# A change to a kernel

A Trainium2 kernel in Tile. Each change is traced through the code before it is run; then its result is given, and at the end why.

## The inputs

From the reference program:

~~~python
D_MODEL = 1024
BATCH = 1
SEQ = 2048
DEPTH = 1
CHUNK = 64
CONV_A_GROUPS = 8
CONV_A_GROUP_DIM = D_MODEL // 16
CONV_A_DIM = CONV_A_GROUPS * CONV_A_GROUP_DIM
CONV_A_WIDTH = 3
DN_HEADS = 4
DN_HEAD_DIM = D_MODEL // 8
DN_DIM = DN_HEADS * DN_HEAD_DIM
DN_CONV_WIDTH = 4
MIX_DIM = CONV_A_DIM + DN_DIM
IN_PROJ_DIM = 3 * CONV_A_DIM + 4 * DN_DIM + 2 * DN_HEADS
N_GROUPS = 4
EXPERTS_PER_GROUP = 8
N_EXPERTS = N_GROUPS * EXPERTS_PER_GROUP
TOP_K = 2
EXPERT_FF = D_MODEL // 2
MOE_BLOCK = 128
EPS = 1e-6
kernel_name = "hybrid_conv_deltanet_hmoe_block"
_drawn_inputs = setup_inputs
def setup_inputs(seed: int = 0) -> dict:
    key = jax.random.key(seed)
    ks = jax.random.split(key, 18)
    f32 = jnp.float32
    def normal(k, shape, scale):
        return jax.random.normal(k, shape, f32) * scale
    def gain(k, shape):
        return 1.0 + 0.05 * jax.random.normal(k, shape, f32)
    dt = jnp.exp(jax.random.uniform(ks[7], (DEPTH, DN_HEADS), f32, math.log(1e-3), math.log(1e-1)))
    return {
        "x": normal(ks[0], (BATCH, SEQ, D_MODEL), 1.0),
        "mix_norm_g": gain(ks[1], (DEPTH, D_MODEL)),
        "w_in": normal(ks[2], (DEPTH, D_MODEL, IN_PROJ_DIM), D_MODEL ** -0.5),
        "conv_a_w": normal(ks[3], (DEPTH, CONV_A_WIDTH, CONV_A_DIM), CONV_A_WIDTH ** -0.5),
        "conv_a_norm_g": gain(ks[4], (DEPTH, CONV_A_DIM)),
        "dn_conv_w": normal(ks[5], (DEPTH, DN_CONV_WIDTH, 3 * DN_DIM), DN_CONV_WIDTH ** -0.5),
        "dn_a_log": jnp.log(jax.random.uniform(ks[6], (DEPTH, DN_HEADS), f32, 1.0, 16.0)),
        "dn_dt_bias": dt + jnp.log(-jnp.expm1(-dt)),
        "dn_norm_g": gain(ks[8], (DEPTH, DN_HEAD_DIM)),
        "w_out": normal(ks[9], (DEPTH, MIX_DIM, D_MODEL), MIX_DIM ** -0.5),
        "ffn_norm_g": gain(ks[10], (DEPTH, D_MODEL)),
        "router_group_w": normal(ks[11], (DEPTH, D_MODEL, N_GROUPS), D_MODEL ** -0.5),
        "router_expert_w": normal(ks[12], (DEPTH, D_MODEL, N_EXPERTS), D_MODEL ** -0.5),
        "w_gate": normal(ks[13], (DEPTH, N_EXPERTS, D_MODEL, EXPERT_FF), D_MODEL ** -0.5),
        "w_up": normal(ks[14], (DEPTH, N_EXPERTS, D_MODEL, EXPERT_FF), D_MODEL ** -0.5),
        "w_down": normal(ks[15], (DEPTH, N_EXPERTS, EXPERT_FF, D_MODEL), EXPERT_FF ** -0.5),
        "final_norm_g": gain(ks[16], (D_MODEL,)),
    }
def setup_inputs(seed=0):
    import zlib
    import numpy as np
    out = dict(_drawn_inputs(seed))
    spreads = {}
    factors = {}
    for name, (base, spread) in spreads.items():
        noise = np.random.default_rng([zlib.crc32(name.encode()), seed]).standard_normal(out[name].shape)
        drawn = base * np.exp(spread * noise) if base else spread * noise
        out[name] = __import__('jax').numpy.asarray(drawn.astype(out[name].dtype))
    for name, factor in factors.items():
        out[name] = (out[name] * factor).astype(out[name].dtype)
    return out
~~~

## The kernel

This version passes the check below. Parts that the changes do not touch are left out, as marked.

~~~python
from contextlib import ExitStack, nullcontext
import concourse.bass as bass
import concourse.tile as tile
from concourse import mybir
from concourse.bass import ds
from concourse._compat import with_exitstack
F32 = mybir.dt.float32
F16 = mybir.dt.float16
BF16 = mybir.dt.bfloat16
I32 = mybir.dt.int32
AF = mybir.ActivationFunctionType
OP = mybir.AluOpType
# ... lines 13 to 15 left out
P = 128
S = 2048
D = 1024
KT = D // P
NT = S // P
NB = 4
TB = S // NB
CB = TB // P
H = 4
EPS = 1e-6
WS = 64.0
NE = 32
FF = 512
def bc(ap, shape):
    return ap.to_broadcast(shape)
@with_exitstack
def hybrid_block(ctx, tc, x, mix_g, w_in, ca_w, ca_g, dn_w, a_log, dt_bias, dn_g, w_out,
# ... lines 33 to 35 left out
    V, A, G, T = nc.vector, nc.scalar, nc.gpsimd, nc.tensor
    consts = ctx.enter_context(tc.tile_pool(name="consts", bufs=1))
    dram = ctx.enter_context(tc.tile_pool(name="dram", bufs=1, space=DRAM))
# ... lines 39 to 44 left out
    V.tensor_scalar(id32, jmp, 0.0, None, op0=OP.is_equal)
    id16 = consts.tile([P, P], F16, name="id16")
    G.tensor_scalar(id16, jmp, 0.0, None, op0=OP.is_equal)
    eps = consts.tile([P, 1], F32, name="eps")
    V.memset(eps, EPS)
    eps2 = consts.tile([P, 1], F32, name="eps2")
    V.memset(eps2, P * EPS * EPS)
    pcol = consts.tile([P, 73], F32, name="pcol")
    gw = consts.tile([P, KT], F32, name="gw")
    ydr = dram.tile([2, KT, P, S], F16, name="ydr")
# ... lines 55 to 71 left out
    def split(hi, lo, src, scale, eng=None):
        A.activation(hi, src, AF.Copy, scale=scale)
        (eng or V).scalar_tensor_tensor(lo, src, scale, hi, op0=OP.mult, op1=OP.subtract)
    def rsqrt(dst, src, scale, add=eps):
        A.activation(dst, src, AF.Ln, bias=add, scale=scale)
        A.activation(dst, dst, AF.Exp, scale=-0.5)
    with ExitStack() as ph1:
        cp = ph1.enter_context(tc.tile_pool(name="cp", bufs=1))
        hTp = ph1.enter_context(tc.tile_pool(name="hTp", bufs=1))
        wstp = ph1.enter_context(tc.tile_pool(name="wstp", bufs=2))
        whlp = ph1.enter_context(tc.tile_pool(name="whlp", bufs=6))
        accp = ph1.enter_context(tc.tile_pool(name="accp", bufs=2, space=PSUM))
        ahalo = cp.tile([P, 2], F32, name="ahalo")
        hT = [hTp.tile([P, 2, KT, TB], F16, name=f"hT{b}") for b in range(NB)]
        w_in_v = w_in[0].rearrange("(k p) c -> p k c", p=P)
        wbs = cp.tile([P, KT, 8], F32, name="wbs")
        wba = cp.tile([P, KT, 2, 8], F16, name="wba")
# ... lines 89 to 95 left out
        def halve_w(st):
            w = whlp.tile([P, 2, KT, P], F16, name="whl")
            split(w[:, 0], w[:, 1], st, WS)
# ... lines 99 to 109 left out
        def slices(g, n):
            for _ in range(n):
# ... lines 112 to 114 left out
        def merge(main, others):
# ... lines 116 to 125 left out
            for g in [main] + [o[0] for o in others]:
                for _ in g or ():
                    pass
        dn = ph1.enter_context(ExitStack())
        if True:
            one = dn.enter_context(tc.tile_pool(name="one", bufs=1))
            lng = dn.enter_context(tc.tile_pool(name="lng", bufs=2))
            two = dn.enter_context(tc.tile_pool(name="two", bufs=2))
            dp = dn.enter_context(tc.tile_pool(name="dp", bufs=3, space=PSUM))
            rp = dn.enter_context(tc.tile_pool(name="rp", bufs=2, space=PSUM))
            op = dn.enter_context(tc.tile_pool(name="op", bufs=1, space=PSUM))
            gmix = one.tile([P, D], F32, name="gmix")
            nc.scalar.dma_start(gmix, mix_g[0:1, :].to_broadcast([P, D]))
# ... lines 139 to 142 left out
            def load_x(b, c):
                pool, tag = ((two, "cv"), (two, "cv"), (two, "raw"), (two, "raw"))[c] if b == 0 else (wstp, "wst")
                xt = pool.tile([P, D], F32, name="xt", tag=tag)
                nc.sync.dma_start(xt, x2[b * TB + c * P:b * TB + (c + 1) * P, :])
                return xt
            def prep(b, xs=None):
                ss = two.tile([P, CB], F32, name="ss")
                for c in range(CB):
                    xt = xs[c] if xs else load_x(b, c)
                    pool, tag = (whlp, "whl") if b else (lng, "kq")
                    hh = pool.tile([P, 2, D], F16, name="hh", tag=tag)
                    A.activation(hh[:, 0], xt, AF.Square, accum_out=ss[:, c:c + 1])
                    (G if b > 1 or b and c % 2 else V).tensor_tensor(xt, xt, gmix, op=OP.mult)
                    rsqrt(ss[:, c:c + 1], ss[:, c:c + 1], 1.0 / D)
                    split(hh[:, 0], hh[:, 1], xt, ss[:, c:c + 1])
                    if b and PSPL:
                        yield 1
                    for i in range(2):
                        pt = dp.tile([P, KT, P], F16, name="d")
                        for k in range(KT):
                            pin(T.transpose(pt[:, k, :], hh[:, i, k * P:(k + 1) * P], id16), b and PPIN)
                        (A.copy if b>1 and i else V.tensor_copy)(hT[b][:, i, :, c * P:(c + 1) * P], pt)
                    yield 1
            gates = {}
            def gate_cols(b):
                pb = dp.tile([P, CB, 2, 8], F32, name="d")
                for c in range(CB):
                    cs = slice(c * P, (c + 1) * P)
# ... lines 171 to 174 left out
                A.activation(t8, pb[:, :, 1, :], AF.Copy, scale=1.0 / WS)
# ... lines 176 to 181 left out
                A.activation(nbeta, nbeta, AF.Exp, scale=-1.0)
# ... lines 183 to 186 left out
                V.tensor_tensor(z[:, 0], ba[:, :, 4:8], bc(dtb[:, None, :], [P, CB, H]), op=OP.add)
                V.tensor_scalar(z[:, 1], z[:, 0], -1.0, None, op0=OP.mult)
                V.tensor_tensor(z[:, 1], z[:, 0], z[:, 1], op=OP.max)
                A.activation(z[:, 1], z[:, 1], AF.Exp, scale=-1.0)
# ... lines 191 to 198 left out
                V.scalar_tensor_tensor(z[:, 0], z[:, 0], -1.0, bc(ea[:, None, :], [P, CB, H]), op0=OP.mult, op1=OP.mult)
# ... lines 200 to 212 left out
                pt = dp.tile([48, P], BF16, name="d")
                pin(T.transpose(pt, g3.rearrange("p a b -> p (a b)"), idb), b and GPIN)
                gr = cp.tile([48, P], BF16, name=f"grow{b}")
                V.tensor_copy(gr, pt)
                gates[b] = (beta, nbeta, nG, eG, gr)
            dscr = dram.tile([H, NB, 2, CB, 8, 16, 16], F32, name="dscr")
            state = {}
            rawprev = {}
            def stage1(h, b, ws, X):
# ... lines 222 to 226 left out
                for i in range(3):
                    acc = X["acc"][i] if i < len(X.get("acc", ())) else (yield from project(ws[i], b))
                    A.activation(raw[:, i, 3:], acc, AF.Copy, scale=1.0 / WS)
# ... lines 230 to 234 left out
                A.activation(zr, acc, AF.Copy, scale=1.0 / WS)
# ... lines 236 to 247 left out
                A.activation(sg[:, :, 0:3], cv, AF.Exp, scale=-1.0)
                A.activation(sg[:, :, 3], zc, AF.Exp, scale=-1.0)
                V.tensor_scalar(sg, sg, 1e18, None, op0=OP.min)
                A.activation(sg, sg, AF.Ln, bias=1.0)
                A.activation(sg, sg, AF.Exp, scale=-1.0)
# ... lines 253 to 257 left out
            def stage2(h, b, X):
# ... lines 259 to 262 left out
                A.activation(q2, qT, AF.Square, scale=P * EPS ** 0.5)
# ... lines 264 to 268 left out
                for c in range(CB):
                    A.activation(junk, pk[:, c], AF.Square, accum_out=kn[:, 0, c:c + 1])
                A.activation(kn[:, 0], kn[:, 0], AF.Ln, bias=eps)
                A.activation(kn[:, 1], kn[:, 0], AF.Exp, scale=-0.5)
                A.activation(kn[:, 2], kn[:, 0], AF.Exp, scale=0.5)
# ... lines 274 to 278 left out
                for c in range(CB):
                    u = c * H + h
                    T.matmul(pG[:, c], bc(sel[:, u:u + 1], [48, P]), grow, start=(c == 0), stop=False,
                             skip_group_check=True)
                eG = one.tile([P, CB, P], F32, name="eG")
                A.activation(eG, pG, AF.Exp)
                T.matmul(pG, idb, bc(mneg[:, None, :], [P, CB, P]), start=False, stop=True, skip_group_check=True)
# ... lines 286 to 291 left out
                G.tensor_tensor(kq, cv[:, :, 0:2], bc(eG[:, :, None, :], [P, CB, 2, P]), op=OP.mult)
                kd = lng.tile([P, CB, P], F32, name="kd")
                V.tensor_tensor(kd, pk, bc(DT[:, :, P - 1:P], [P, CB, P]), op=OP.mult)
# ... lines 295 to 313 left out
                pt = dp.tile([P, CB, P], F32, name="d")
                for c in range(CB):
                    T.transpose(pt[:, c], cv[:, c, 2, :], id32)
                vt = lng.tile([P, CB, P], F32, name="vt")
                V.tensor_tensor(vt, pt, bc(kn[:, 2, :, None], [P, CB, P]), op=OP.mult)
# ... lines 319 to 322 left out
                for i in range(1, 16):
                    q = pr[:, 0:i * i].rearrange("p (m j) -> p m j", m=i)
                    V.tensor_tensor(q, Ts[:, 0:i, 0:i].rearrange("p j m -> p m j"),
                                    bc(fs[:, None, 0:i, i], [32, i, i]), op=OP.mult)
# ... lines 327 to 335 left out
            def stage3(h, b, X):
                q2, eL, kq, kd, E, it, vt, d2, kn, zr = (X[n] for n in ("q2", "eL", "kq", "kd", "E", "it", "vt", "d2",
                                                                       "kn", "zr"))
                for _ in range(S3D):
                    yield 1
                Tm = one.tile([P, CB, P], F32, name="Tm")
                V.tensor_tensor(Tm.rearrange("p c (k m) -> p c k m", m=16),
                                bc(d2[:, :, None, :], [P, CB, 8, 16]), bc(bd[:, None, :, None], [P, CB, 8, 16]),
# ... lines 344 to 351 left out
                V.tensor_tensor(Yz.rearrange("p c (g q w) -> p c g q w", q=2, w=16)[:, :, :, 0],
                                py.rearrange("p c (g w) -> p c g w", w=16),
                                bc(part(lmask, 0)[:, None], [P, CB, 4, 16]), op=OP.mult)
# ... lines 355 to 363 left out
                lo, up = (slice(0, 32), slice(64, 96)), (slice(32, 64), slice(96, 128))
# ... lines 365 to 378 left out
                pt = dp.tile([h2, CB, h2], F32, name="d")
                for c in range(CB):
                    T.transpose(pt[:, c], U[0:h2, c, 0:h2], id32[0:h2, 0:h2])
                V.tensor_copy(Tm[0:h2, :, 0:h2], pt)
# ... lines 383 to 394 left out
                for c in range(CB):
# ... lines 396 to 409 left out
                    if not (b == NB - 1 and c == CB - 1):
# ... lines 411 to 424 left out
                A.activation(osq, po, AF.Square)
# ... lines 426 to 433 left out
            def store_y(m, b, y, pool):
                yh = pool.tile([P, 2, TB], F16, name="yh")
                split(yh[:, 0], yh[:, 1], y, 1.0)
# ... lines 437 to 439 left out
            for h in range(H):
                for b in range(NB):
# ... lines 442 to 452 left out
            def conv_a(m, b, ws):
                acc = yield from project(ws[0], b)
                cs = at("acs", [P, TB])
                A.activation(cs, acc, AF.Copy, scale=1.0 / WS)
# ... lines 457 to 472 left out
                A.activation(osq, cv, AF.Square)
# ... lines 474 to 485 left out
            def main2():
                for m in range(4):
                    nxt = load_ws(wcache.setdefault(H + m + 1, []), cols_a(m + 1) if m < 3 else ())
                    for b in range(NB):
# ... lines 490 to 507 left out
            acc0 = [accp.tile([P, TB], F32, name="acc") for _ in range(2)]
            p0 = prep(0, xs)
            ws = wcache[0] = []
            def tile0(c):
                cs = slice(c * P, (c + 1) * P)
# ... lines 513 to 533 left out
            split(wba[:, :, 0, :], wba[:, :, 1, :], wbs, WS)
# ... lines 535 to 544 left out
            pi, ji, sh = (mtmp[:, q].bitcast(I32) for q in (0, 1, slice(2, 4)))
# ... lines 546 to 556 left out
            V.scalar_tensor_tensor(pf[:, 2, :], pf[:, 1, :], 1.0, pf[:, 0, :], op0=OP.add, op1=OP.is_equal)
# ... lines 558 to 563 left out
            V.tensor_tensor(bd, pf[:, 0, 0:8], pf[:, 1, :].rearrange("p (b i) -> p b i", i=16)[:, :, 0], op=OP.is_equal)
            blocks(6)
            bones = cp.tile([P, P], F32, name="bones")
            V.tensor_tensor(bones, pf[:, 0, :], pf[:, 1, :], op=OP.is_equal)
# ... lines 568 to 585 left out
            for i in range(len(units) + 2):
# ... lines 587 to 591 left out
                if i < NB:
                    others.append((gate_cols(i) if i else gt0, GTN, GTP))
                if i + 1 < NB:
                    others.append((prep(i + 1), PREP[i], PRP))
                if i < len(units) and i % NB == NB - 1:
                    h = i // NB + 1
                    cols = [1536 + 512 * q + P * h for q in range(4)] if h < H else cols_a(0)
                    others.append((load_ws(wcache.setdefault(h, []), cols), len(cols)))
                if i < len(units):
                    merge(main1(i), others)
                else:
                    merge(slices(rest, 32), others)
            dn.close()
            o1 = ctx.enter_context(tc.tile_pool(name="o1", bufs=2, side="right", reuse_waits="tile"))
            o2 = ctx.enter_context(tc.tile_pool(name="o2", bufs=2, side="right", reuse_waits="tile"))
            opj = ctx.enter_context(ExitStack())
            wop = opj.enter_context(tc.tile_pool(name="wop", bufs=1, side="right", reuse_waits="tile"))
            yp = opj.enter_context(tc.tile_pool(name="yp", bufs=2, side="right", reuse_waits="tile"))
            ap = ph1.enter_context(tc.tile_pool(name="ap", bufs=1, reuse_waits="tile"))
            app = ph1.enter_context(tc.tile_pool(name="app", bufs=2, space=PSUM, reuse_waits="tile"))
            where.update({n: (ap, n) for n in ("au", "acv", "osq", "yh")}, pn=(app, "pn"), acs=(ap, "acs2"))
            wo = wop.tile([P, 2, KT, D], F16, name="wo")
            w_out_v = w_out[0].rearrange("(k p) c -> p k c", p=P)
            def load_wo():
                for k in range(KT):
                    st = wstp.tile([P, D], F32, name="wst")
                    nc.sync.dma_start(st, w_out_v[:, k, :])
                    split(wo[:, 0, k], wo[:, 1, k], st, WS)
                    yield 1
            merge(slices(rest, 48), [(load_wo(), KT)])
            for _ in rest:
                pass
    if "y" in dbg:
        nc.sync.dma_start(dbg["y"], ydr)
    if dbg.get("stop") == "y":
        return
    IO = bass.IndirectOffsetOnAxis
    SYNC = mybir.DependencyInfo(mybir.DependencyClass.Sync, mybir.DependencyReason.DATA)
# ... lines 630 to 637 stand in the diff
    acc_d = dram.tile([S, D], F32, name="acc_d")
    h2_d = dram.tile([S, 2 * D], F16, name="h2_d")
    gt_d = dram.tile([S * NE, 1], F32, name="gt_d")
    fl_d = dram.tile([S, 2], F32, name="fl_d")
    rt = ctx.enter_context(tc.tile_pool(name="rt", bufs=1, reuse_waits="tile"))
    moe = ctx.enter_context(ExitStack())
    mw = moe.enter_context(tc.tile_pool(name="mw", bufs=2, reuse_waits="tile"))
    mst = moe.enter_context(tc.tile_pool(name="mst", bufs=5, reuse_waits="tile"))
    stages = [mst]
    psA = moe.enter_context(tc.tile_pool(name="psA", bufs=3, space=PSUM, reuse_waits="tile"))
    psT = moe.enter_context(tc.tile_pool(name="psT", bufs=2, space=PSUM, reuse_waits="tile"))
    psL = moe.enter_context(tc.tile_pool(name="psL", bufs=2, space=PSUM, reuse_waits="tile"))
    psB = moe.enter_context(tc.tile_pool(name="psB", bufs=1, space=PSUM, reuse_waits="tile"))
    W = {}
    lastw = [None]
    nstage = [0]
    def stage(pool=None):
        if pool is None:
            nstage[0] += 1
            pool = stages[nstage[0] % len(stages)]
        return pool.tile([P, D], F32, name="mst")
    def load_part(key, e, i):
        if i < 2:
            if i == 0:
                W[key, 0] = mw.tile([P, 2, KT, 2, FF], F16, name="wgu")
            w = W[key, 0]
            vs = [src[0][ds(e, 1)].rearrange("o (k p) f -> p (o k) f", p=P) for src in (w_gate, w_up)]
            for k in range(i * KT // 2, (i + 1) * KT // 2):
                st = stage().rearrange("p (q f) -> p q f", q=2)
                for q in range(2):
                    lastw[0] = nc.sync.dma_start(st[:, q], vs[q][:, k, :]).ins
                split(w[:, 0, k], w[:, 1, k], st, gw[:, k:k + 1])
                yield 1
        else:
            w = mw.tile([P, 2, FF // P, D], F16, name="wd")
            W[key, 2] = w
            v = w_down[0][ds(e, 1)].rearrange("o (k p) f -> p (o k) f", p=P)
            for k in range(FF // P):
                st = stage()
                lastw[0] = nc.sync.dma_start(st, v[:, k, :]).ins
                split(w[:, 0, k], w[:, 1, k], st, WS)
# ... lines 679 to 681 left out
            yield from load_part(key, e, i)
    OH = rt.tile([P, 2, NT, NE], F16, name="OH")
    Ms = rt.tile([P, NT + 1, NE], F16, name="Ms")
    V.memset(Ms[:, 0], 0.0)
    pos = rt.tile([P, 2, NT], F32, name="pos")
    tok = rt.tile([P, NT], F32, name="tok")
    G.iota(tok, pattern=[[P, NT]], base=-S, channel_multiplier=1, allow_small_or_imprecise_dtypes=True)
    trs = rt.tile([P, P], F16, name="trs")
    V.tensor_scalar(trs, jmp, 0.0, None, op0=OP.is_gt)
    on16 = rt.tile([P, P], F16, name="on16")
    V.memset(on16, 1.0)
    iot = rt.tile([P, max(CAPS)], F32, name="iot")
    G.iota(iot, pattern=[[1, max(CAPS)]], base=0, channel_multiplier=0, allow_small_or_imprecise_dtypes=True)
    mhalf = rt.tile([P, 4], F32, name="mhalf")
    V.memset(mhalf, -0.5)
    pcolf = rt.tile([P, 1], F32, name="pcolf")
    G.iota(pcolf, pattern=[[0, 1]], base=0, channel_multiplier=1, allow_small_or_imprecise_dtypes=True)
    caps = rt.tile([NE, NE], F32, name="caps")
    for r, c in enumerate(CAPS):
        if r == 0 or CAPS[r - 1] != c:
            G.memset(caps[:, r:], float(c))
    dn8 = rt.tile([P, 8], F32, name="dn8")
    V.tensor_scalar(dn8, iot[:, 0:8], -1.0, 16.0, op0=OP.mult, op1=OP.add)
    wrs = o1.tile([P, KT, 36], F32, name="wrs", tag="hx", bufs=1)
    nc.scalar.dma_start(wrs[:, :, 0:4], rg_w[0].rearrange("(k p) c -> p k c", p=P))
    nc.scalar.dma_start(wrs[:, :, 4:36], re_w[0].rearrange("(k p) c -> p k c", p=P))
    wr = rt.tile([P, KT, 2, 36], F16, name="wr")
    for k in range(KT):
        split(wr[:, k, 0, :], wr[:, k, 1, :], wrs[:, k], gw[:, k:k + 1])
    CM = max(CAPS)
    tabT = psB.tile([NE, CM], F32, name="tabT", tag="b")
    tabE = rt.tile([NE, CM], F16, name="tabE")
    tabG = rt.tile([P, NE, 2], I32, name="tabG")
    tabS = rt.tile([P, NE, 2], I32, name="tabS")
    gix = rt.tile([P, NE, 2], I32, name="gix")
    selT = rt.tile([NE, NST], F16, name="selT")
# ... lines 718 to 723 stand in the diff
        m = o2.tile([P, CB, 1], F32, name="fm")
        V.tensor_reduce(m, oh, axis=AX, op=OP.max)
        V.tensor_tensor(oh, oh, bc(m, shape), op=OP.is_equal)
    def route(b):
        ts = slice(b * CB, (b + 1) * CB)
        sh4, sh8, sh32 = [P, CB, 4], [P, CB, 8], [P, CB, 4, 8]
        gl = o2.tile(sh4, F32, name="gl")
        m = o2.tile([P, 6, CB, 1], F32, name="rm")
        L = logits[b]
        V.tensor_reduce(m[:, 0], L[:, :, 0:4], axis=AX, op=OP.max)
        V.tensor_tensor(gl, L[:, :, 0:4], bc(m[:, 0], sh4), op=OP.subtract)
        goh = o2.tile(sh4, F32, name="goh")
        first_of(goh, gl, sh4, 4)
        A.activation(gl, gl, AF.Exp)
        yield 1
        V.tensor_reduce(m[:, 1], gl, axis=AX, op=OP.add)
        el = o2.tile(sh32, F32, name="el", bufs=1)
        V.tensor_tensor(el, L[:, :, 4:36].rearrange("p t (g e) -> p t g e", g=4), bc(goh[:, :, :, None], sh32),
                        op=OP.mult)
        s8 = o2.tile([P, 3, CB, 8], F32, name="s8")
        V.tensor_reduce(s8[:, 0], el.rearrange("p t g e -> p t e g"), axis=AX, op=OP.add)
        V.tensor_reduce(m[:, 2], s8[:, 0], axis=AX, op=OP.max)
        V.tensor_tensor(s8[:, 0], s8[:, 0], bc(m[:, 2], sh8), op=OP.subtract)
        yield 1
        first_of(s8[:, 1], s8[:, 0], sh8, 8)
        V.scalar_tensor_tensor(s8[:, 0], s8[:, 1], -3e38, s8[:, 0], op0=OP.mult, op1=OP.add)
        V.tensor_reduce(m[:, 2], s8[:, 0], axis=AX, op=OP.max)
        V.tensor_tensor(s8[:, 0], s8[:, 0], bc(m[:, 2], sh8), op=OP.subtract)
        yield 1
        first_of(s8[:, 2], s8[:, 0], sh8, 8)
        for k in range(2):
            V.tensor_tensor(OH[:, k, ts].rearrange("p t (g e) -> p t g e", g=4), bc(goh[:, :, :, None], sh32),
                            bc(s8[:, 1 + k, :, None, :], sh32), op=OP.mult)
        yield 1
        M = o2.tile([P, CB, NE], F16, name="M")
        V.tensor_tensor(M, OH[:, 0, ts], OH[:, 1, ts], op=OP.add)
        pp = psL.tile([P, CB, NE], F32, name="pl")
        for c in range(CB):
            t = b * CB + c
            V.tensor_tensor(Ms[:, t + 1], Ms[:, t], M[:, c], op=OP.add)
            T.matmul(pp[:, c], trs, M[:, c], start=True, stop=False)
            T.matmul(pp[:, c], on16, Ms[:, t], start=False, stop=True)
        yield 1
        pq = o2.tile([P, 2, CB, NE], F16, name="pq", bufs=1)
        V.tensor_tensor(pq, OH[:, :, ts], bc(pp[:, None], [P, 2, CB, NE]), op=OP.mult)
        V.tensor_reduce(pos[:, :, ts], pq, axis=AX, op=OP.add)
# ... lines 770 to 789 stand in the diff
        V.tensor_tensor(m[:, 5], m[:, 4], m[:, 2], op=OP.mult)
        gt = o2.tile([P, 2, CB, NE], F32, name="gt", bufs=1)
        for k in range(2):
# ... lines 793 to 798 stand in the diff
        yield 1
    def pick():
        pc = psL.tile([P, NE], F32, name="pl")
        T.matmul(pc, on16, Ms[:, 2 * CB], start=True, stop=True)
        kp = o2.tile([P, NE, 2], F32, name="kp", bufs=1)[:, :, 0]
        V.scalar_tensor_tensor(kp, pc, -float(NE), iot[:, 0:NE], op0=OP.mult, op1=OP.subtract)
        m = o2.tile([P, 1], F32, name="km")
        sel = o2.tile([P, NE], F32, name="sel", bufs=1)
        for e in range(NSP):
            V.tensor_reduce(m, kp, axis=AX, op=OP.max)
            V.tensor_scalar(sel, kp, m, None, op0=OP.is_equal)
            V.scalar_tensor_tensor(kp, sel, -1e6, kp, op0=OP.mult, op1=OP.add)
            jk = o2.tile([P, NE], F32, name="jk32", bufs=1)
            V.scalar_tensor_tensor(jk, iot[:, 0:NE], 1.0, sel, op0=OP.mult, op1=OP.mult, accum_out=sidf[:, e:e + 1])
            if e:
                V.scalar_tensor_tensor(sbig, sel, 1e6 - e, sbig, op0=OP.mult, op1=OP.add)
            else:
                V.tensor_scalar(sbig, sel, 1e6, None, op0=OP.mult)
            yield 1
        V.tensor_copy(sid, sidf[0:1])
        V.tensor_tensor(selT, bc(pcolf[0:NE], [NE, NST]), sidf[0:NE, 0:NST], op=OP.is_equal)
        yield 1
    def entries(w, r, i, src, end, ids):
        gfx = o2.tile([P, NE, 2], F32, name="gfx", tag="kp", bufs=1)
        V.tensor_scalar(tabS[0:w, r, i], src, float(S), None, op0=OP.add)
        V.tensor_scalar(gfx[0:w, r, i], src, float(S), float(end - 1), op0=OP.add, op1=OP.min)
        V.tensor_copy(tabG[0:w, r, i], gfx[0:w, r, i])
        V.scalar_tensor_tensor(gix[0:w, r, i], gfx[0:w, r, i], float(NE), ids, op0=OP.mult, op1=OP.add)
    tiles = {}
    logits = {}
    ybs = {}
    def load_yb(t):
        yb = yp.tile([P, 2, KT, 2 * P], F16, name="yb")
        for i in range(2):
            nc.sync.dma_start(yb[:, i], ydr[i, :, :, t * P:(t + 2) * P].rearrange("k p t -> p k t"))
        ybs[t] = ybs[t + 1] = yb
    def load_x(t):
        x1 = o1.tile([P, D], F32, name="x1")
        nc.sync.dma_start(x1, x2[t * P:(t + 1) * P, :])
        tiles[t] = [x1]
    def tile_a(t):
        c = t % 2
        x1 = tiles[t][0]
        yb = ybs[t]
        for n in range(2):
            po = psA.tile([P, FF], F32, name="a")
            q = 0
            for k in range(KT):
                for i, j in ((0, 0), (0, 1), (1, 0)):
                    T.matmul(po, yb[:, i, k, c * P:(c + 1) * P], wo[:, j, k, n * FF:(n + 1) * FF],
                             start=(q == 0), stop=(q == 3 * KT - 1))
                    q += 1
                    if q % 4 == 0:
# ... lines 852 to 865 stand in the diff
        hh = tiles.pop(t)[1]
        hx = o1.tile([P, 2, KT, P], F16, name="hx", bufs=1)
        for i in range(2):
# ... lines 869 to 875 stand in the diff
            T.matmul(pl, hx[:, 0, k], wr[:, k], start=(k == 0), stop=False)
            T.matmul(pl[:, 0], hx[:, 1, k], wr[:, k, 0], start=False, stop=(k == KT - 1))
        lt = o2.tile([P, 36], F32, name="lt")
        A.activation(lt, pl[:, 1], AF.Copy, scale=1.0 / WS)
        if t % CB == 0:
            logits[t // CB] = o2.tile([P, CB, 36], F32, name="L")
        V.scalar_tensor_tensor(logits[t // CB][:, t % CB], pl[:, 0], 1.0 / WS, lt, op0=OP.mult, op1=OP.add)
        yield 1
    class Job:
        def __init__(self, key, chunks):
# ... lines 886 to 899 stand in the diff
        yield 1
    def turn(J):
        J.xT = m2.tile([P, 2, KT, CM], F16, name="xT")
        off = 0
        for xr, (ix, gx, sx, cw) in zip(J.xr, J.chunks):
            for i in range(2):
                px = psT.tile([P, KT, P], F16, name="t")
                for k in range(KT):
                    T.transpose(px[:, k, 0:cw], xr[0:cw, i, k, :], id16[0:cw, 0:cw])
                V.tensor_copy(J.xT[:, i, :, off:off + cw], px[:, :, 0:cw])
                yield 1
            off += cw
    def gate_up(J):
        n, xT = J.n, J.xT
        J.ac = m2.tile([P, 2, FF // P, CM], F16, name="ac")
        for f in range(FF // P):
            pg = psA.tile([P, 2, 256], F32, name="a")
            for q in range(2):
                wq = W[J.key, 0]
                z = 0
                for k in range(KT):
                    for i, j in ((0, 0), (0, 1), (1, 0)):
                        T.matmul(pg[:, q, 0:n], wq[:, i, k, q, f * P:(f + 1) * P], xT[:, j, k, 0:n],
                                 start=(z == 0), stop=(z == 3 * KT - 1))
                        z += 1
                        if z % 12 == 0:
                            yield 1
            sl = m2.tile([P, CM], F32, name="sl")
            A.activation(sl[:, 0:n], pg[:, 0, 0:n], AF.Silu, scale=1.0 / WS)
            V.scalar_tensor_tensor(sl[:, 0:n], pg[:, 1, 0:n], ACS / WS, sl[:, 0:n], op0=OP.mult, op1=OP.mult)
            split(J.ac[:, 0, f, 0:n], J.ac[:, 1, f, 0:n], sl[:, 0:n], 1.0)
    def add(J):
        sc = []
        for yo, (ix, gx, sx, cw) in zip(J.yo, J.chunks):
            st = G.indirect_dma_start(out=acc_d, out_offset=IO(ap=sx, axis=0), in_=yo[0:cw], in_offset=None,
                                      bounds_check=S - 1, oob_is_err=False, compute_op=OP.add)
# ... lines 936 to 943 left out
    def down(J):
        n, ac, wd = J.n, J.ac, W[J.key, 2]
        J.yo = J.base or [o1.tile([P, D], F32, name="yo", tag="x1") for _ in J.chunks]
        if len(J.chunks) == 1:
            for q in range(2):
                py = psL.tile([P, FF], F32, name="pl")
                z = 0
                for k in range(FF // P):
                    for i, j in ((0, 0), (0, 1), (1, 0)):
                        T.matmul(py[0:n], ac[:, i, k, 0:n], wd[:, j, k, q * FF:(q + 1) * FF],
                                 start=(z == 0), stop=(z == 3 * FF // P - 1))
# ... lines 955 to 957 left out
                yq = J.yo[0][0:n, q * FF:(q + 1) * FF]
                if J.base:
                    V.scalar_tensor_tensor(yq, py[0:n], J.gs[0][0:n], yq, op0=OP.mult, op1=OP.add)
                else:
                    A.activation(yq, py[0:n], AF.Copy, scale=J.gs[0][0:n])
        else:
            yts = []
            def back(d2):
                q = d2 // 2
                if d2 % 2 == 0:
                    J.py = [psL.tile([P, FF], F32, name="pl") for _ in J.chunks]
                off = 0
                for py, (ix, gx, sx, cw) in zip(J.py, J.chunks):
                    for u in range(2):
                        c = (d2 % 2) * 2 + u
                        T.transpose(py[0:cw, c * P:(c + 1) * P], yts[d2][:, u, off:off + cw], id32)
                    off += cw
                if d2 % 2:
                    for yo, py, g, (ix, gx, sx, cw) in zip(J.yo, J.py, J.gs, J.chunks):
                        A.activation(yo[0:cw, q * FF:(q + 1) * FF], py[0:cw], AF.Copy, scale=g[0:cw])
            for d2 in range(4):
                pg = psA.tile([P, 2, 256], F32, name="a")
                for u in range(2):
                    d = 2 * d2 + u
                    z = 0
                    for k in range(FF // P):
                        for i, j in ((0, 0), (0, 1), (1, 0)):
                            T.matmul(pg[:, u, 0:n], wd[:, i, k, d * P:(d + 1) * P], ac[:, j, k, 0:n],
                                     start=(z == 0), stop=(z == 3 * FF // P - 1))
                            z += 1
                    yield 1
                yt = m2.tile([P, 2, CM], F32, name="yt", bufs=2)
# ... lines 990 to 1003 left out
    for t in range(NT):
        if t + 1 < NT:
            load_x(t + 1)
            if t % 2 == 0 and t + 2 < NT:
# ... lines 1008 to 1018 left out
    for _ in hid:
        pass
    opj.close()
    m2 = moe.enter_context(tc.tile_pool(name="m2", bufs=2, side="right", reuse_waits="tile"))
    mst2 = moe.enter_context(tc.tile_pool(name="mst2", bufs=5, side="right", reuse_waits="tile"))
# ... lines 1024 to 1028 left out
    bix = rt.tile([P, NT], I32, name="bix")
    eid = rt.tile([1, NE], I32, name="eid")
    ecol = rt.tile([NE, 1], F16, name="ecol")
    V.tensor_copy(ecol, pcolf[0:NE])
    ohr = rt.tile([NE, NE], F16, name="ohr")
    nblk = rt.tile([1, 1], I32, name="nblk")
    ov_d = dram.tile([P, NB2, 4], I32, name="ov_d")
    def ranks():
        pc = psL.tile([P, NE], F32, name="pl")
        T.matmul(pc, on16, Ms[:, NT], start=True, stop=True)
        V.tensor_copy(cnt, pc)
        V.tensor_scalar(ky, iot[:, 0:NE], -1.0, float(NE - 1), op0=OP.mult, op1=OP.add)
        V.scalar_tensor_tensor(ky, cnt, float(NE), ky, op0=OP.mult, op1=OP.add)
        V.tensor_tensor(ky, ky, sbig, op=OP.max)
# ... lines 1043 to 1045 left out
        V.scalar_tensor_tensor(sc32, ky[0:NE], 1.0, id32[0:NE, 0:NE], op0=OP.mult, op1=OP.mult, accum_out=rc[:, 0:1])
        V.scalar_tensor_tensor(sc32, ky[0:NE], rc[:, 0:1], on16[0:NE, 0:NE], op0=OP.is_gt, op1=OP.mult, accum_out=rc[:, 1:2])
        V.tensor_scalar(ohr, iot[0:NE, 0:NE], rc[:, 1:2], None, op0=OP.is_equal)
        V.scalar_tensor_tensor(sc32, ohr, 1.0, caps, op0=OP.mult, op1=OP.mult, accum_out=rc[:, 2:3])
        cc16 = rt.tile([NE, 2], F16, name="cc16")
# ... lines 1051 to 1053 left out
        T.matmul(pe[:, 0], bc(cc16[:, 0:1], [NE, P]), id16[0:NE, 0:NE], start=True, stop=True)
        T.matmul(pe[:, 1], bc(ecol, [NE, P]), ohr, start=True, stop=True)
        T.matmul(pe[:, 2], bc(cc16[:, 1:2], [NE, P]), id16[0:NE, 0:NE], start=True, stop=True)
# ... lines 1057 to 1059 left out
    def places():
        dyn = slice(NST, NE)
        for i, w in ((0, P), (1, CM - P)):
            pt = psL.tile([P, NE], F32, name="pl")
            T.matmul(pt[0:w], tabE[:, i * P:i * P + w], ohr, start=True, stop=True)
            entries(w, dyn, i, pt[0:w, dyn], S, eidf[0:w, dyn])
# ... lines 1066 to 1073 left out
    def others():
        m = o2.tile([P, 4, 2, NT], F32, name="om", tag="tk", bufs=1)
        fl = o2.tile([P, NT, 2], F32, name="fl", tag="pq", bufs=1)
        for i, row in ((0, last), (1, capE)):
            pq = o1.tile([P, 2, NT, NE], F32, name="pq2", tag="hx", bufs=1)
            V.tensor_tensor(pq, OH, bc(row[:, None, None, :], [P, 2, NT, NE]), op=OP.mult)
# ... lines 1080 to 1082 left out
        V.tensor_tensor(m[:, 1], pos, m[:, 1], op=OP.is_ge)
# ... lines 1084 to 1094 left out
    def visits():
        for l in range(LAST):
            G.indirect_dma_start(out=flp[:, l], out_offset=None, in_=fl_d,
                                 in_offset=IO(ap=tabG[:, NE - LAST + l, 0:1], axis=0))
            yield 1
        to = tabS[:, NE - LAST:, 0]
# ... lines 1101 to 1105 left out
    def overflows():
        V.tensor_tensor(nov, cnt, capE, op=OP.subtract)
        V.tensor_scalar(nov, nov, 0.0, float(P - 1), op0=OP.max, op1=OP.add)
        ni = o2.tile([P, NE], I32, name="ni", tag="sel", bufs=1)
        V.tensor_copy(ni, nov)
        V.tensor_scalar(ni, ni, 7, None, op0=OP.arith_shift_right)
# ... lines 1112 to 1114 left out
        sft = o2.tile([P, NE], F32, name="sft", tag="jk32", bufs=1)
# ... lines 1116 to 1120 left out
        V.tensor_tensor(nov, oend, nov, op=OP.subtract)
        yield 1
    def overflow():
        tk = o2.tile([P, 5, 2, NT], F32, name="tk", bufs=1)
        rk, cp_, tmp, hi, val = (tk[:, i] for i in range(5))
        vi = o2.tile([P, 2, NT], I32, name="vi", tag="pq", bufs=1)
        sh = [P, 2, NT, NE]
        for dst, row in ((cp_, capE), (rk, nov)):
            pq = stage(mst).rearrange("p (k t e) -> p k t e", k=2, e=NE)
            V.tensor_tensor(pq, OH, bc(row[:, None, None, :], sh), op=OP.mult)
            V.tensor_reduce(dst, pq, axis=AX, op=OP.add)
        V.tensor_tensor(val, pos, cp_, op=OP.is_ge)
        V.tensor_tensor(val, val, bc(tok[:, None, :], [P, 2, NT]), op=OP.mult)
        V.tensor_tensor(hi, pos, cp_, op=OP.subtract)
        V.tensor_scalar(hi, hi, 0.0, None, op0=OP.max)
        V.tensor_copy(vi, hi)
        V.tensor_scalar(vi, vi, 7, None, op0=OP.arith_shift_right)
        V.tensor_copy(tmp, vi)
        V.scalar_tensor_tensor(hi, tmp, -float(P), hi, op0=OP.mult, op1=OP.add)
        V.tensor_tensor(rk, rk, tmp, op=OP.add)
        pt = psB.tile([P, NB2], F32, name="tab2", tag="b")
        for k in range(2):
            for b in range(NB):
                ts = slice(b * CB, (b + 1) * CB)
                Ao = o2.tile([P, CB, P], F16, name="Ao", tag="Aoh")
                V.tensor_tensor(Ao, bc(iot[:, None, 0:P], [P, CB, P]), bc(hi[:, k, ts, None], [P, CB, P]),
                                op=OP.is_equal)
                Bf = o2.tile([P, CB, NB2], F16, name="Bf", tag="oht")
                V.tensor_tensor(Bf, bc(iot[:, None, 0:NB2], [P, CB, NB2]), bc(rk[:, k, ts, None], [P, CB, NB2]),
                                op=OP.is_equal)
                V.tensor_tensor(Bf, Bf, bc(val[:, k, ts, None], [P, CB, NB2]), op=OP.mult)
                for c in range(CB):
                    t = b * CB + c
                    T.matmul(pt, Ao[:, c], Bf[:, c], start=(k == 0 and t == 0), stop=(k == 1 and t == NT - 1))
        oex = o2.tile([P, NB2], F32, name="oex", tag="gt", bufs=1)
        sh = [P, NE, NE]
        for q in range(2):
            big = stage(mst).rearrange("p (a b) -> p a b", a=NE)
            V.tensor_tensor(big, bc(iot[:, q * NE:(q + 1) * NE, None], sh), bc(oend[:, None, :], sh), op=OP.is_ge)
            V.tensor_reduce(oex[:, q * NE:(q + 1) * NE], big, axis=AX, op=OP.add)
        V.tensor_scalar(oex, oex, float(NE - 1), None, op0=OP.min)
        ovt = mst.tile([P, NB2, 4], I32, name="ovt", tag="mst")
        V.tensor_scalar(ovt[:, :, 0], pt, float(S), None, op0=OP.add)
        ovf = o2.tile([P, NB2], F32, name="ovf", tag="el", bufs=1)
        V.tensor_scalar(ovf, pt, float(S), float(S - 1), op0=OP.add, op1=OP.min)
        V.tensor_copy(ovt[:, :, 1], ovf)
        V.scalar_tensor_tensor(ovt[:, :, 2], ovf, float(NE), oex, op0=OP.mult, op1=OP.add)
        V.tensor_copy(ovt[:, :, 3], oex)
        nc.gpsimd.dma_start(ov_d, ovt)
    GU, DN = 17, 9
    early = [Job(e, [(tabG[0:C1, e, 0:1], gix[0:C1, e, 0:1], tabS[0:C1, e, 0:1], C1)]) for e in range(NST)]
    order = []
    lo_, hi_ = NST, NE - LAST
    while lo_ < hi_:
        order.append(lo_)
        lo_ += 1
        if lo_ < hi_:
            hi_ -= 1
            order.append(hi_)
    order += range(NE - LAST, NE)
    jobs = list(early)
    for r in order:
# ... lines 1183 to 1189 stand in the diff
    def drain(*gs):
        for g in gs:
            for _ in g:
                pass
    GT = 2
    loads, adds, outs = [], [], []
    def apart(st, others):
        for o in others:
            tc.declare_no_dep(st.ins, o.ins, reason="rows of other tokens")
    def square(x, s, n=P):
        jk = m2.tile([P, D], F16, name="jk", tag="yt")
        A.activation(jk[0:n], x, AF.Square, accum_out=s)
    def root(s):
        V.tensor_scalar(s, s, 1.0 / D, EPS, op0=OP.mult, op1=OP.add)
        G.tensor_tensor(s, s, mhalf[0:s.shape[0], 0:s.shape[1]], op=OP.pow)
    def gain(x, s, n=P, dst=None):
        V.scalar_tensor_tensor(x if dst is None else dst, x, s, gfin[0:n], op0=OP.mult, op1=OP.mult)
    def store_rows(x, ix, more=True):
        st = G.indirect_dma_start(out=out2, out_offset=IO(ap=ix, axis=0), in_=x, in_offset=None,
                                  bounds_check=S - 1, oob_is_err=False)
        if more:
            apart(st, outs)
            outs.append(st)
    xs = {}
    def load_tiles(t0):
        for t in range(t0, t0 + GT):
            xs[t] = stage()
            st = G.indirect_dma_start(out=xs[t], out_offset=None, in_=acc_d,
                                      in_offset=IO(ap=bix[:, t:t + 1], axis=0), bounds_check=S - 1,
                                      oob_is_err=False)
            apart(st, adds)
            for o in sums:
                tc.add_manual_dep(st.ins, o.ins.name, SYNC, reason="the sums of the experts before")
            loads.append(st)
            yield 1
    def norm_tiles(t0):
        s = o2.tile([P, GT], F32, name="ss4")
# ... lines 1227 to 1236 left out
    def rows_of(ix, cw, xf):
        G.indirect_dma_start(out=xf[0:cw], out_offset=None, in_=acc_d, in_offset=IO(ap=ix, axis=0))
        return xf[0:cw]
    def norm_rows(x, dst=None):
        n = x.shape[0]
        s = o2.tile([P, 1], F32, name="ss1", bufs=4)[0:n]
# ... lines 1243 to 1252 left out
    def sums_before(J):
        J.so = rows_of(J.chunks[0][0], J.n, m2.tile([P, D], F32, name="so", bufs=1))
        yield 1
    def second_sums(J, l):
# ... lines 1257 to 1259 left out
        s = o2.tile([P, 1], F32, name="ss1", bufs=4)[0:n]
# ... lines 1261 to 1268 left out
    def part(j, i):
# ... lines 1270 to 1272 left out
        if i == 0:
            src = sid if r < NSP else eid
            with tc.issue_after(lastw[0]):
# ... lines 1276 to 1278 left out
    drain(prio(seq(tile_b(NT - 1), rts, route(NB - 1), fetch(early[0]), fetch(early[1]), turn(early[0]), ranks()), 200))
# ... lines 1280 to 1286 left out
    for j, J in enumerate(jobs):
# ... lines 1288 to 1290 left out
        tl = GT * l if 0 <= l and GT * l < NT else None
# ... lines 1292 to 1306 left out
        if l == 0:
            gfin = o1.tile([P, D], F32, name="gfin", tag="hx", bufs=1)
            nc.sync.dma_start(gfin, fin_g.rearrange("(o d) -> o d", o=1).to_broadcast([P, D]))
# ... lines 1310 to 1335 left out
    with tc.For_i(0, nb_, 1) as i:
        overflow()
        ox = o2.tile([P, 4], I32, name="ox")
# ... lines 1339 to 1348 left out
def kernel(**inputs):
# ... lines 1350 to 1360 left out
    args.append(nc.dram_tensor("out_0_dram", (1, S, D), F32, kind="ExternalOutput").ap())
# ... lines 1362 to 1365 left out
~~~

## The check

Each version is built for the chip and then run in the instruction-level simulator with its race detector on. The run must end, and the outputs must be finite and agree with the reference within bounds. A version can fail by a data race, a semaphore race, a deadlock, NaN or inf, wrong values, a read of memory that it has not written, or a refusal by the build. The simulator fills memory that was never written with NaN and refuses most reads of bytes that still belong to an earlier tile. Tile gives a tile its slot at its first write; tiles of one tag take their slots in the order in which the code first writes them, while other ready work may be reordered; a deadlock over slots is found when the kernel is built.

## Change 1, to the kernel above

~~~diff
--- before.py
+++ after.py
@@ -630,8 +630,8 @@
     NSP = 3
     NST = 2
     C1 = P
-    CAPS = [C1, C1, C1, 216, 188, 176, 172, 164, 160, 156, 152, 148, 148, 144, 144, 144, 140, 136, 136, 136,
-            132, 132, 128, 128, 124, 124, 124, 120, 120, 120, 116, 112]
+    CAPS = [C1, C1, C1, 216, 192, 176, 176, 168, 160, 160, 152, 152, 152, 144, 144, 144, 144, 136, 136, 136,
+            136, 136, 128, 128, 128, 128, 128, 128, 128, 128, 128, 112]
     NB2 = 2 * NE
     LAST = 9
     ACS = 4.0
@@ -718,6 +718,14 @@
     sbig = rt.tile([P, NE], F32, name="sbig")
     sidf = rt.tile([P, NSP], F32, name="sidf")
     sid = rt.tile([1, NSP], I32, name="sid")
+    def latest(*es):
+        es = [e.engine for e in es or (A, V)]
+        found = {}
+        for i in reversed(nc.cur_bb.bb.instructions):
+            if i.engine in es:
+                found.setdefault(i.engine, i)
+                if len(found) == len(es):
+                    return list(found.values())
     def first_of(oh, val, shape, n):
         V.scalar_tensor_tensor(oh, val, 0.0, bc(dn8[:, None, 0:n] if len(shape) == 3 else dn8[:, 0:n], shape),
                                op0=OP.is_ge, op1=OP.mult)
@@ -770,20 +778,30 @@
         yield 1
         oht = o2.tile([P, 2, CB, NE], F16, name="oht")
         V.tensor_tensor(oht, OH[:, :, ts], bc(tok[:, None, ts, None], [P, 2, CB, NE]), op=OP.mult)
+        Aoh = [o2.tile([P, CB, CM], F16, name="Aoh") for _ in range(2)]
+        def table(k, w):
+            V.tensor_tensor(Aoh[k][:, :, w], bc(iot[:, None, w], [P, CB, w.stop - w.start]),
+                            bc(pos[:, k, ts, None], [P, CB, w.stop - w.start]), op=OP.is_equal)
+            for c in range(CB):
+                T.matmul(tabT[:, w], oht[:, k, c], Aoh[k][:, c, w], start=(b == 0 and k == 0 and c == 0),
+                         stop=(b == NB - 1 and k == 1 and c == CB - 1), skip_group_check=True)
         for k in range(2):
-            Aoh = o2.tile([P, CB, CM], F16, name="Aoh")
-            V.tensor_tensor(Aoh, bc(iot[:, None, 0:CM], [P, CB, CM]), bc(pos[:, k, ts, None], [P, CB, CM]),
-                            op=OP.is_equal)
-            for c in range(CB):
-                T.matmul(tabT, oht[:, k, c], Aoh[:, c], start=(b == 0 and k == 0 and c == 0),
-                         stop=(b == NB - 1 and k == 1 and c == CB - 1), skip_group_check=True)
+            table(k, slice(0, CM if b < NB - 1 else C1))
             yield 1
+        held = ExitStack()
         if b == NB - 1:
-            V.tensor_copy(tabE, tabT)
+            V.tensor_copy(tabE[:, 0:C1], tabT[:, 0:C1])
             p0 = psL.tile([P, NST], F32, name="pl")
             T.matmul(p0, tabE[:, 0:C1], selT, start=True, stop=True)
             entries(C1, slice(0, NST), 0, p0, S, sidf[:, 0:NST])
+            mark = latest(V)[0]
             yield 1
+            with tc.issue_after(mark):
+                for k in range(2):
+                    table(k, slice(C1, CM))
+                V.tensor_copy(tabE[:, C1:], tabT[:, C1:])
+            yield 1
+            held.enter_context(tc.issue_after(mark))
         A.activation(m[:, 2], m[:, 2], AF.Exp)
         V.scalar_tensor_tensor(m[:, 3], m[:, 2], 1.0, m[:, 1], op0=OP.add, op1=OP.mult)
         V.reciprocal(m[:, 4], m[:, 3])
@@ -793,6 +811,7 @@
             V.scalar_tensor_tensor(gt[:, k], OH[:, k, ts], 1.0 / (WS * ACS), bc(m[:, 4 + k], [P, CB, NE]),
                                    op0=OP.mult, op1=OP.mult)
         V.tensor_tensor(gt[:, 0], gt[:, 0], gt[:, 1], op=OP.add)
+        held.close()
         nc.gpsimd.dma_start(gt_d[b * TB * NE:(b + 1) * TB * NE, :].rearrange("(t p e) o -> p t (e o)", p=P, e=NE),
                             gt[:, 0])
         yield 1
@@ -852,14 +871,23 @@
                         yield 1
             V.scalar_tensor_tensor(x1[:, n * FF:(n + 1) * FF], po, 1.0 / WS, x1[:, n * FF:(n + 1) * FF],
                                    op0=OP.mult, op1=OP.add)
-        hh = o1.tile([P, 2, D], F16, name="hh")
-        tiles[t].append(hh)
-        ss = o2.tile([P, 1], F32, name="ss2")
-        A.activation(hh[:, 0], x1, AF.Square, accum_out=ss)
+            if n == 0:
+                hh = o1.tile([P, 2, D], F16, name="hh")
+                tiles[t].append(hh)
+                ss = o2.tile([P, 2], F32, name="ss2")
+            if t == NT - 1:
+                A.activation(hh[:, 0, n * FF:(n + 1) * FF], x1[:, n * FF:(n + 1) * FF], AF.Square, scale=D ** -0.5,
+                             accum_out=ss[:, n:n + 1])
+        if t < NT - 1:
+            A.activation(hh[:, 0], x1, AF.Square, accum_out=ss[:, 0:1])
+            V.tensor_scalar(ss[:, 0:1], ss[:, 0:1], 1.0 / D, EPS, op0=OP.mult, op1=OP.add)
+        else:
+            V.tensor_scalar(ss[:, 0:1], ss[:, 0:1], ss[:, 1:2], EPS, op0=OP.add, op1=OP.add)
         nc.scalar.dma_start(acc_d[t * P:(t + 1) * P, :], x1)
-        V.tensor_scalar(ss, ss, 1.0 / D, EPS, op0=OP.mult, op1=OP.add)
+        ss = ss[:, 0:1]
         G.tensor_tensor(ss, ss, mhalf[:, 0:1], op=OP.pow)
-        split(hh[:, 0], hh[:, 1], x1, ss)
+        for h in (slice(0, D),) if t < NT - 1 else (slice(0, FF), slice(FF, D)):
+            split(hh[:, 0, h], hh[:, 1, h], x1[:, h], ss)
         nc.sync.dma_start(h2_d[t * P:(t + 1) * P, :], hh.rearrange("p a b -> p (a b)"))
         yield 1
     def tile_b(t):
@@ -869,7 +897,10 @@
             pt = psT.tile([P, KT, P], F16, name="t")
             for k in range(KT):
                 T.transpose(pt[:, k, :], hh[:, i, k * P:(k + 1) * P], id16)
-            A.activation(hx[:, i], pt, AF.Copy)
+            if i and t == NT - 1:
+                V.tensor_copy(hx[:, i], pt)
+            else:
+                A.activation(hx[:, i], pt, AF.Copy)
             yield 1
         pl = psL.tile([P, 2, 36], F32, name="pl")
         for k in range(KT):
@@ -886,14 +917,18 @@
             self.key, self.chunks = key, chunks
             self.n = sum(c[3] for c in chunks)
             self.base = None
+    def even(n):
+        return -(-n // 16) * 16
     def gather(J, pool, tag, end=S):
         J.xr, J.gs = [], []
         for ix, gx, sx, cw in J.chunks:
+            cw = even(cw)
             xr = pool.tile([P, 2, KT, P], F16, name="xr", tag=tag)
             G.indirect_dma_start(out=xr[0:cw].rearrange("p a k c -> p (a k c)"), out_offset=None, in_=h2_d[0:end, :],
                                       in_offset=IO(ap=ix, axis=0))
             J.xr.append(xr)
         for ix, gx, sx, cw in J.chunks:
+            cw = even(cw)
             g = o2.tile([P, 1], F32, name="gs", bufs=6)
             G.indirect_dma_start(out=g[0:cw], out_offset=None, in_=gt_d[0:end * NE, :], in_offset=IO(ap=gx, axis=0))
             J.gs.append(g)
@@ -1183,7 +1218,7 @@
         ch = []
         for i, cw in enumerate((min(CAPS[r], P), CAPS[r] - P)):
             if cw > 0:
-                ch.append((tabG[0:cw, r, i:i + 1], gix[0:cw, r, i:i + 1], tabS[0:cw, r, i:i + 1], cw))
+                ch.append((tabG[0:even(cw), r, i:i + 1], gix[0:even(cw), r, i:i + 1], tabS[0:cw, r, i:i + 1], cw))
         jobs.append(Job(r, ch))
     def fetch(J):
         yield from gather(J, o1, "hh")
~~~

### Trace

1. Hunks in order.
- `CAPS`: new capacities per rank. Touches `CM`, the second-chunk widths and `caps`.
- `latest`: a helper that scans `nc.cur_bb.bb.instructions`.
- `route`: two `Aoh` tiles up front, and `table(k, w)` splits the `tabT`/`tabE` columns at `C1` for the last block. `issue_after(mark)` and `held` are added.
- `held.close()` before the `gt_d` store.
- `tile_a`: `hh` and `ss` ([P,2]) are made at n == 0. The last tile takes its square in halves and splits in halves.
- `tile_b`: for the last tile, one `hx` copy moves to Vector.
- `even` and `gather`: widths round up to multiples of 16 in `xr`, `g`.
- `ch`: `tabG` and `gix` slices become `0:even(cw)`; `tabS` stays `0:cw`.

2. `CAPS` length: 20 values on the first line and 12 on the second give 32 = NE. The maximum is 216, so CM = 216 as before. Ranks 23 to 31 (LAST = 9) are 128 eight times, then 112, all at most P, so `visits`, which reads only `tabG[..., 0:1]`, still covers them. Second-chunk widths are 88 (r=3), 64, 48, 48, 40, 32, 32, 24 three times, 16 four times, 8 five times. The `caps` loop writes each new value from its first rank onward, so equal neighbours are handled.

3. Does splitting `tabT` disturb the accumulation? `tabT` is [32, 216] F32, 864 bytes in one bank and one quadrant. `start` is true only for b=0, k=0, c=0, where w = slice(0,216). Every later matmul has start False, including both parts at b=3. Columns 0:128 at b=3 receive 2×4 matmuls and columns 128:216 receive the same number later, so each column gets 4×2×4 = 32 contributions in all. The early `stop` on columns 0:128 has no effect on the bits, as the Trainium skill's PSUM page states. No second clear occurs.

4. Could `V.tensor_copy(tabE[:, 0:C1], tabT[:, 0:C1])` collide with the later matmuls into columns 128:216 of the same bank? The two are on different engines in one tile, and Tile serializes same-bank pairs of two engines within a tensor. The later matmuls therefore wait for the copy, and the copy waits for the earlier matmuls. `p0` reads only `tabE[:, 0:C1]`, which is written by then. `places` reads `tabE[:, 128:216]`, written by the second copy, which is traced in `route(NB - 1)`; the drain runs `ranks()` after that route. No race.

5. `Aoh` slots: `o2` has bufs=2, and two tiles of [P,4,216] F16 are made per route. First writes come in order k=0, then k=1. In block 3 each tile is first written in 0:128 and later in 128:216; its readers are matmuls on the same slice. The other user of the tag is `Ao` in `overflow`, which comes much later. The next route's tile needs only the earlier matmuls to finish. No slot cycle. Later-written columns are never read before `table(k, slice(C1, CM))` writes them.

6. Can `issue_after(mark)` form a cycle? `latest(V)[0]` returns the most recently traced Vector instruction, and at least one exists from `entries`. The edges go from later-traced Vector instructions back to it. The first block contains no `yield`. The second opens after a `yield`, and the printed lines up to `held.close()` contain none. For b < 3, `held` is an empty ExitStack whose close does nothing. These edges only point backward in trace order, so by themselves they close no cycle.

7. `tile_a`, middle tile t=7: `hh` is created at n=0 and written after the loop. `ss[:, 0:1]` is written by the accumulator, then scaled; column 1 is never read. Last tile t=15: n=0 writes `ss[:,0]` = sum over 512 of x²/1024 (scale D**-0.5 inside the square), n=1 writes `ss[:,1]`. `V.tensor_scalar(ss[:, 0:1], ss[:, 0:1], ss[:, 1:2], EPS, op0=add, op1=add)` gives mean + EPS: an F32 pointer scalar with an immediate, all in SBUF, which is legal. The first square reads `x1[:, 0:512]` after its n=0 update. The two splits overwrite all of `hh[:,0]` and fill all of `hh[:,1]` before the `h2_d` store. The values agree.

8. `tile_b`: `V.tensor_copy(hx[:, i], pt)` reads F16 PSUM and writes F16 SBUF. Vector may read PSUM in any dtype at an aligned address. Closed.

9. `gather` widths: `xr[0:even(cw)]` and `g[0:even(cw)]` write at most 128 partitions of tiles with P partitions. `turn` and `down` read only `0:cw` or `0:n`. For early jobs and first chunks, cw is 128 or 112, both multiples of 16. The indices must match the widened rows, and `ch` supplies `tabG[0:even(cw), r, i:i + 1]` and the same for `gix`.

10. Who writes those index rows? In `places`: `for i, w in ((0, P), (1, CM - P))`, then `entries(w, dyn, i, ...)`. For i=1, w = 216 − 128 = 88. `entries` writes `tabG[0:w, r, i]` and `gix[0:w, r, i]`, partitions 0 to 87. By rank:
- r=31, i=0: even(112)=112, written rows 0:128, fine.
- r=17, i=1: cw=8, even=16, inside 88.
- r=7, i=1: cw=40, even=48, inside 88.
- r=4, i=1: cw=64, inside 88.
- r=3, i=1: cw=88, even(88) = -(-88 // 16) × 16 = 96. The read is `tabG[0:96, 3, 1:2]`, and rows 88 to 95 lie outside `entries`' write.

11. Is there another writer of rows 88:96 at [3, 1]? `route` calls `entries(C1, slice(0, NST), 0, ...)`, which covers ranks 0 and 1 with i=0 only. The tile is declared as `rt.tile([P, NE, 2], I32, name="tabG")` and no printed line fills it. Lines 1066 to 1073 and 1024 to 1028 are left out. The old code read only `0:cw`, at most 88 rows, so it needed no fill there. On the printed lines the suspicion stands.

12. Consequence: the indirect gather for rank 3, second chunk, takes 96 offsets, of which eight come from bytes never written or left by an earlier pool. That gather carries no `bounds_check`. The index read itself is a read of unwritten memory, and its values would also address `h2_d` out of range. `gix[0:96, 3, 1:2]` repeats the fault for `gt_d`. That rows 88:96 of `xr` are later unused does not help, because the offsets are consumed by the DMA. Rank 3 is always a job, since `order` starts at NST=2 and covers every rank, so the fault is met on every schedule.

13. Weighing: the table split, order edges, half squares and copies all close. The only fault is the rounding from 88 to 96 against tables written for `CM - P` = 88 rows. It is certain on the printed lines, short of a fill in the left-out ones. The forecast is a read of memory that was never written, at the gather for rank 3.

Verdict before the run: it reads memory that it has not written, or goes out of bounds (chance of passing: 10 in 100).

### Result

The version read memory that it had not written, or went out of bounds.

~~~text
RuntimeError: Attempt to read data for sbuf tensor gix_8825 (id: 825) accessed memory that's potentially conflicting with
  - gates0_574 (line 179, id: 55)
~~~

## Trying a fix

Steps 10 to 12 found it. The message names `gix_8825` (id 825), whose unwritten bytes still belong to `gates0_574` (line 179, id 55). `tabG` has the same gap. A repair must supply valid offsets in the padding rows; filling both tables keeps `CM` and the widened gathers.

~~~diff
--- before.py
+++ after.py
@@ -715,4 +715,6 @@
     tabS = rt.tile([P, NE, 2], I32, name="tabS")
     gix = rt.tile([P, NE, 2], I32, name="gix")
+    V.memset(tabG, 0)
+    V.memset(gix, 0)
     selT = rt.tile([NE, NST], F16, name="selT")
     sbig = rt.tile([P, NE], F32, name="sbig")
~~~

Rows 88 to 95 of rank 3, second chunk, now hold offset 0, which lies inside `h2_d` and `gt_d`; the rows fetched through it are never used. `entries` overwrites the real rows later, on the same engine. No tile grows. The risks are the earlier first writes, which wait on the older pools as the neighbouring `rt` tiles do, an integer memset that the build may dislike, and a later fault so far hidden. Chance of passing: 83 in 100.

The patched version passed the check.

The pass bears out the missing index rows in `gix`; it does not test either memset alone, and the patched version was not run on a chip. The patch cures the fault: the padding offsets are defined and in range, the rounding of 88 to 96 stays, and the price is two Vector memsets. "A repair must supply valid offsets in the padding rows" is too strong: limiting `even` to the 88 written rows would also serve.

## Why change 1 failed

The deciding rule is the checker's: it refuses a read of bytes that still belong to an earlier tile. The row arithmetic is the code's. Before the change each chunk read `0:cw` offset rows, never more than the rows that `entries` fills.

A chip may be harmed (not run): stale bits become DMA offsets. Discarding the extra destination rows does not prevent that; an offset of 0 does.

The trace in hindsight. Steps 10 to 12 decided it. One remark in step 2 is false: `visits` does not read only `tabG[..., 0:1]`, since it also takes `tabS[:, NE - LAST:, 0]`; that is first-chunk data too, so the step's conclusion stands. The result settles the doubt over the left-out lines for `gix`. It does not settle `tabG`, whose gather is traced first for the same rows yet is not named; why it drew no complaint is not shown. The patched version touches only the two index tables, so its pass agrees with what steps 3 to 8 found for the `tabT` split, the `issue_after` edges, the half squares and the copy to `hx`. No second fault showed.

To carry over. When a change rounds up the row count of an indirect DMA, compare the rounded count of each chunk with the rows its index table's writer fills, above all at the largest chunk, where the writer's limit need not be a multiple of the rounding. Offsets of padding rows must be written even when the rows they fetch are discarded, and they must be in range unless a bounds check drops them.
